# A change to a kernel

A Trainium2 kernel in Tile. Each change is traced through the code before it is run; then its result is given, and at the end why.

## The inputs

From the reference program:

~~~python
D_MODEL = 2048
BATCH = 1
SEQ = 256
DEPTH = 1
N_HEADS = 16
QK_NOPE_DIM = 128
ROPE_DIM = 64
V_HEAD_DIM = 128
Q_LORA_RANK = 512
KV_LORA_RANK = 512
MLA_WIDTH = N_HEADS * V_HEAD_DIM
CONV_WIDTH = D_MODEL
CONV_K = 3
ROPE_THETA = 10000.0
RMS_EPS = 1e-6
BLOCK_Q = 128
IN_SPLIT = [
    Q_LORA_RANK,
    KV_LORA_RANK,
    ROPE_DIM,
    MLA_WIDTH,
    CONV_WIDTH,
    CONV_WIDTH,
    CONV_WIDTH,
    CONV_WIDTH,
    D_MODEL,
    D_MODEL,
]
IN_TOTAL = sum(IN_SPLIT)
CHUNK = 64
N_META = 16
Q_BLOCK = 128
N_BRANCH = 2
BRANCH_WIDTH = D_MODEL // 2
HD_A = 128
H_A = BRANCH_WIDTH // HD_A
KV_A = H_A // 2
ROT_A = HD_A // 4
H_IDX = D_MODEL // 128
D_IDX = 64
ROT_IDX = D_IDX // 4
TOPK_MAX = 256
DK_B = 128
H_B = BRANCH_WIDTH // DK_B
DV_B = BRANCH_WIDTH // H_B
ROPE_THETA_2 = 500000.0
EPS = 1e-6
N_IN = sum(SPLIT_SIZES)
_drawn_inputs = setup_inputs
def setup_inputs(seed=0):
    out = dict(first_inputs(seed))
    for name, value in second_inputs(seed + 1).items():
        if name != "x":
            out[name + "_2"] = value
    return out
def setup_inputs(seed=0):
    import zlib
    import numpy as np
    out = dict(_drawn_inputs(seed))
    spreads = {}
    factors = {'q_a_norm_g': 8.0,
     'kv_a_norm_g': 8.0,
     'post_norm_g': 3.682,
     'hgrn_lb_logits_2': 8.0,
     'norm_g_2': 5.945,
     'q_norm_g_2': 8.0,
     'k_norm_g_2': 8.0,
     'idx_k_norm_g_2': 8.0,
     'hgrn_out_norm_g_2': 8.0}
    for name, (base, spread) in spreads.items():
        noise = np.random.default_rng([zlib.crc32(name.encode()), seed]).standard_normal(out[name].shape)
        drawn = base * np.exp(spread * noise) if base else spread * noise
        out[name] = __import__('jax').numpy.asarray(drawn.astype(out[name].dtype))
    for name, factor in factors.items():
        out[name] = (out[name] * factor).astype(out[name].dtype)
    return out
~~~

## The kernel

This version passes the check below. Parts that the changes do not touch are left out, as marked.

~~~python
from contextlib import ExitStack
import numpy as np
import concourse.bass as bass
import concourse.tile as tile
from concourse import mybir
import concourse._compat as _compat
def _warn_once_fixed(msg, *args, **kwargs):
    kwargs.pop("level", None)
    pass
_compat.warn_once_per_call_stack = _warn_once_fixed
_compat.log.warn_once_per_call_stack = _warn_once_fixed
try:
# ... lines 13 to 21 left out
OP = mybir.AluOpType
PSUM = bass.MemoryType.PSUM
EPS = 1e-6
T = 256
NM = 16
TK = T + NM
# ... lines 28 to 35 left out
    A = np.arange
# ... lines 37 to 122 left out
PLAN = _plan()
NCH = len(PLAN)
# ... lines 125 to 131 left out
_CST = {}
# ... lines 133 to 136 left out
NCST = _n
def _constants():
# ... lines 139 to 142 left out
    c[:, _CST["mask"]] = np.concatenate([causal, np.zeros((128, 128)), causal], axis=1)
# ... lines 144 to 146 left out
    tabs = np.zeros((4, 128, TK), np.float32)
    pos = np.arange(TK).astype(np.float32)
    for i, (rd, size) in enumerate(((32, 128), (16, 64))):
        inv = (500000.0 ** (-np.arange(0, rd, 2) / rd)).astype(np.float32)
        ang = inv[:, None] * pos[None]
        cs = np.ones((size, TK), np.float32)
        sn = np.zeros((size, TK), np.float32)
        cs[:rd] = np.tile(np.cos(ang), (2, 1))
        sn[:rd] = np.concatenate([-np.sin(ang), np.sin(ang)])
# ... lines 156 to 160 left out
        B = 1 << j
        t = np.array([b * 2 * B + B + o for b in range(64 // B) for o in range(B)])
        m = (s[:, None] // (2 * B) == t[None] // (2 * B)) & (s[:, None] % (2 * B) < B)
        lev[:, j] = np.tile(m, (1, 2))
# ... lines 165 to 175 stand in the diff
        self.done = {}
        self.credit = 0.0
        self.now = 0
    def add(self, cost, fn, *args, after=()):
        self.q.append((cost, fn, args, after))
    def mark(self, key):
        self.done[key] = self.now
    def pop(self, late=True):
        for n, (cost, fn, args, after) in enumerate(self.q[:8]):
            if all(k[1:] in self.done if k[0] == "~" else k in self.done and (late or self.done[k] < self.now)
                   for k in after):
                self.q.pop(n)
                self.credit -= cost
                fn(*args)
                self.mark((fn.__name__,) + args[:2])
                return True
        return False
    def run(self, budget):
        self.credit = min(self.credit + budget, budget)
        while self.credit > 0 and self.q and self.pop(False):
            pass
    def need(self, key):
        while key not in self.done:
            assert self.q and self.pop(), key
def body(ctx, tc, a):
    nc = tc.nc
    PE, V, A, G = nc.tensor, nc.vector, nc.scalar, nc.gpsimd
    const = ctx.enter_context(tc.tile_pool(name="const", bufs=1))
    wpool = ctx.enter_context(tc.tile_pool(name="weights", bufs=1))
    dpool = ctx.enter_context(tc.tile_pool(name="dram", bufs=1, space=bass.MemoryType.DRAM))
    fpool = ctx.enter_context(tc.tile_pool(name="fine", bufs=1))
# ... lines 207 to 218 stand in the diff
        return ppool.tile([128, 512], F32, name="sd", tag="sd", bufs=3)
    vec = const.tile([128, NVEC], F32, name="vec")
    A.dma_start(vec, a["vec"])
    cst = const.tile([128, NCST], F32, name="cst")
# ... lines 223 to 228 stand in the diff
    ones = cst[:, _CST["ones"]]
    raw, hi, lo = {}, {}, {}
    RAW = 4
    state = {"live": 0}
# ... lines 233 to 262 stand in the diff
        def put(self, src, sl=slice(None), scale=None):
            if scale is None:
                A.activation(self.h[:, sl], src, AF.Copy)
                V.tensor_sub(self.l[:, sl], src, self.h[:, sl].bitcast(F32))
            else:
                A.activation(self.h[:, sl], src, AF.Copy, scale=scale)
                V.scalar_tensor_tensor(self.l[:, sl], src, scale, self.h[:, sl].bitcast(F32),
                                       op0=OP.mult, op1=OP.subtract)
            return self
    def mm3(ps, i, ws, x, xs, first, last):
        wh, wl = hi[i][:, ws], lo[i][:, ws]
        PE.matmul(ps, wh, x.h[:, xs], start=first, stop=False)
        PE.matmul(ps, wh, x.l[:, xs], start=False, stop=False)
        PE.matmul(ps, wl, x.h[:, xs], start=False, stop=last)
    def mm_full(i, xs_list, sl=slice(0, T), half=None):
        ps = acc_bank()[:, :sl.stop - sl.start]
        nk = len(xs_list)
        for k in range(nk):
            if k == nk // 2 and half is not None:
                half()
            mm3(ps, i, slice(128 * k, 128 * k + 128), xs_list[k], sl, k == 0, k == nk - 1)
        return ps
    def mm_cols(i, xs_list, o, ncol):
        ps = acc_bank()[:, :T]
        nk = len(xs_list)
        for k in range(nk):
            mm3(ps, i, slice(ncol * k + 128 * o, ncol * k + 128 * o + 128), xs_list[k], slice(0, T),
                k == 0, k == nk - 1)
        return ps
    def rsqrt(out, v, y, u):
        A.activation(y, v, AF.Sqrt)
        V.reciprocal(y, y)
        V.tensor_mul(u, v, y)
# ... lines 296 to 301 stand in the diff
    rr = {}
    def x_dma(k):
        xin[k] = fine()
        nc.sync.dma_start(xin[k], a["xT"][:, 256 * k:256 * k + 256])
    def x_split(k):
        H1.append(Split().put(xin[k], scale=vc("pre_g", k)))
# ... lines 308 to 354 stand in the diff
        V.tensor_scalar(ang, ang, inv, None, op0=OP.mult)
        n = fine()
        big = 1.5 * 2.0 ** 23
        V.tensor_scalar(n, ang, 1.0 / (2 * np.pi), None, op0=OP.mult)
        V.tensor_scalar(n, n, big, None, op0=OP.add)
        V.tensor_scalar(n, n, big, None, op0=OP.subtract)
        c1 = 6.28125
        c2 = 0.0019350051879882812
        c3 = 2 * np.pi - c1 - c2
        for c in (c1, c2, c3):
# ... lines 365 to 370 stand in the diff
        ab = fine()
        A.activation(ab, ang, AF.Abs)
        V.tensor_scalar(ab, ab, -1.0, float(np.pi / 2), op0=OP.mult, op1=OP.add)
        A.activation(rr["cos"], ab, AF.Sin)
# ... lines 375 to 409 stand in the diff
        V.stream_shuffle(t[rows], ps, _swap(half))
        if g is None:
            V.tensor_mul(t[rows], t[rows], s)
            V.tensor_mul(out, ps, c)
        else:
            V.scalar_tensor_tensor(t[rows], t[rows], gs, s, op0=OP.mult, op1=OP.mult)
            V.scalar_tensor_tensor(out, ps, g, c, op0=OP.mult, op1=OP.mult)
        V.tensor_add(out, out, t[rows])
# ... lines 418 to 420 left out
    def krope_scale():
        V.tensor_mul(kr["k"], kr["k"], rr["r1"])
    KN, QN, QR, VV, PT, ATT = {}, {}, {}, {}, {}, {}
    SM = {}
    def attn_s1(h):
        ps = side_bank()[:, :384]
        e, half = h // 2, slice(64 * (h % 2), 64 * (h % 2) + 64)
        for t, sl, n in ((0, slice(0, 128), 128), (1, slice(128, 384), 256)):
            PE.matmul(ps[:, sl], QN[h][:, 128 * t:128 * t + 128], KN[h][:, :n], start=True, stop=False)
            PE.matmul(ps[:, sl], QR[e][half, 128 * t:128 * t + 128], kr["k"][half, :n], start=False, stop=True)
        p, m, sm = wide(384), col(2), col(2)
# ... lines 432 to 443 left out
        if h % 2:
            del QR[e]
    def attn_s2(h):
        ps = side_bank()[:, :384]
        for j in range(3):
            PE.transpose(ps[:, 128 * j:128 * j + 128], SM[h][:, 128 * j:128 * j + 128], ident)
        PT[h] = wide(384)
        A.activation(PT[h], ps, AF.Copy)
        del SM[h]
    def attn_s3(h):
        ps = side_bank()[:, :T]
        c = slice(128 * (h % 2), 128 * (h % 2) + 128)
# ... lines 456 to 459 left out
        A.activation(ATT[h], ps, AF.Copy)
        del PT[h]
        if h % 2:
            del VV[0, h // 2], VV[1, h // 2]
    for n in range(20):
        if 0 <= n - 3 < 16:
            side.add(0.3, attn_s3, n - 3, after=[("attn_s2", n - 3)])
# ... lines 467 to 484 stand in the diff
        V.scalar_tensor_tensor(U[f], u[:, 0:T], vc("cw0", f), U[f], op0=OP.mult, op1=OP.add)
    def silu(ps, r, n=T):
        z, s = fine(n), fine(n)
        V.tensor_mul(z, ps, r)
# ... lines 489 to 496 left out
    YC, YA, ACC, MG, OG, XT = [], [], {}, [], [], []
    def b_gate(f, ps):
        V.tensor_mul(U[f], ps, U[f])
        V.tensor_mul(U[f], U[f], rr["r1"])
    def z_conv(f, ps):
        z = silu(ps, rr["r1"])
        V.tensor_mul(z, z, U.pop(f))
        YC.append(Split().put(z))
    def g_conv(f, ps):
        tmp["g"] = gate(ps, rr["r1"])
    def o_conv(f, ps):
        ACC[f] = fine()
        V.tensor_mul(ACC[f], ps, tmp.pop("g"))
    def z_mla(h, ps):
        z = silu(ps, rr["r1"])
        V.tensor_mul(z, z, ATT.pop(h))
        YA.append(Split().put(z))
    def o_mla(f, ps):
        g = tmp.pop("g")
        V.tensor_mul(g, ps, g)
        V.tensor_add(g, g, ACC.pop(f))
        MG.append(Split().put(g))
    def out1(f, ps, s):
        sq = fine()
        A.activation(sq, ps, AF.Square)
        og = fine()
        if f < 15:
            A.activation(og, ps, AF.Copy, scale=vc("post_g", f))
        else:
            V.tensor_scalar(og, ps, vc("post_g", f), None, op0=OP.mult)
        OG.append(og)
        if f == 0:
            tmp["ss"] = sq
        elif f < 15:
# ... lines 531 to 539 stand in the diff
        return s
    def x_reload(f):
        t = fine()
        A.dma_start(t, a["xT"][:, 256 * f:256 * f + 256])
        XT.append(t)
    H2 = []
    XS = slice(NM, TK)
    meta = {}
    tabs = []
    def meta_load():
        meta["T"] = fine()
        A.dma_start(meta["T"], a["metaT"])
    def tab_load():
        for i in range(4):
            t = fine(TK)
# ... lines 555 to 571 stand in the diff
        H2.append(s)
    def h2_scaled(q):
        for k in range(4 * q, 4 * q + 4):
            G.tensor_tensor(XT[k], XT[k], rr["s"], op=OP.mult)
    def h2_put(ks, scale=False):
        def low(k):
            V.scalar_tensor_tensor(H2[k].l[:, XS], OG[k], vc("g2", k), H2[k].h[:, XS].bitcast(F32),
                                   op0=OP.mult, op1=OP.subtract)
        last = None
        for k in ks:
            if scale:
                V.tensor_mul(XT[k], XT[k], rr["s"])
            V.tensor_add(OG[k], XT[k], OG[k])
            A.activation(H2[k].h[:, XS], OG[k], AF.Copy, scale=vc("g2", k))
            if last is not None:
                low(last)
            last = k
# ... lines 589 to 616 stand in the diff
        V.reciprocal(t, t)
        rr["sinv"] = t
    def x1_make(k0):
        for k in range(k0, k0 + 4):
            G.tensor_tensor(OG[k], OG[k], rr["sinv"], op=OP.mult)
            nc.sync.dma_start(x1_dram[:, 256 * k:256 * k + 256], OG[k])
            OG[k] = None
    def x1_load(f):
        OG[f] = fine()
        A.dma_start(OG[f], x1_dram[:, 256 * f:256 * f + 256])
    ki, QI, WI = {}, {}, {}
    def kiw_evac(ps):
        ki["k"], ki["w"], ki["sq"] = fine(TK), fine(T), fine(TK)
        A.activation(ki["sq"][:64], ps[:64], AF.Square)
# ... lines 631 to 646 stand in the diff
        for t in range(2):
            PE.transpose(ps[:, 16 * t:16 * t + 16], ki["w"][64:80, 128 * t:128 * t + 128], ident[64:80, 64:80])
        w = col(32)
        for t in range(2):
            V.tensor_scalar(w[:, 16 * t:16 * t + 16], ps[:, 16 * t:16 * t + 16], rr["R2c2"][:, t:t + 1], IDX_SCALE,
                            op0=OP.mult, op1=OP.mult)
        WI["w"] = w
    def qi_evac(t, ps):
        QI[t] = fine()
        rotate(ps, 8, tabs[2][:, NM:], tabs[3][:, NM:], QI[t])
    NK0 = NM + 128
    BOTH = ((0, slice(0, NK0), NK0), (1, slice(NK0, NK0 + TK), TK))
    sel = {}
    def idx_head(h):
        ps = side_bank()[:, :NK0 + TK]
        half = slice(64 * (h % 2), 64 * (h % 2) + 64)
        for t, sl, n in BOTH:
            PE.matmul(ps[:, sl], QI[h // 2][half, 128 * t:128 * t + 128], ki["k"][half, :n], start=True, stop=True)
        r = wide(NK0 + TK)
        A.activation(r, ps, AF.Relu)
        w = WI["w"]
        if h == 0:
            sel["s"] = wide(NK0 + TK)
        for t, sl, n in BOTH:
            wc = w[:, 16 * t + h:16 * t + h + 1]
            if h == 0:
                V.tensor_scalar(sel["s"][:, sl], r[:, sl], wc, None, op0=OP.mult)
            else:
                V.scalar_tensor_tensor(sel["s"][:, sl], r[:, sl], wc, sel["s"][:, sl], op0=OP.mult, op1=OP.add)
        if h % 2:
            del QI[h // 2]
# ... lines 678 to 681 left out
    def sel_round(r):
        s = sel["s"]
        for t, sl, n in BOTH:
            m8 = col(8)
            V.max(m8, s[:, sl])
            V.match_replace(s[:, sl], m8, s[:, sl], TAKEN)
    def sel_pen():
        s = sel["s"]
        V.tensor_scalar(s, s, -2e38, NEG, op0=OP.is_gt, op1=OP.mult)
    KA, Q2, V2, VM2, OA, fq = {}, {}, {}, {}, {}, {}
    def ka_evac(h, ps):
# ... lines 693 to 707 stand in the diff
        rotate(ps, 16, tabs[0][:, NM:], tabs[1][:, NM:], Q2[h], T, vc("qn_g"), vc("qn_gs"))
    def q2_stat(h):
        ps = side_bank()[:, :2]
        for t in range(2):
# ... lines 712 to 718 stand in the diff
        V.tensor_scalar(c, c, 1.0 / 128, EPS, op0=OP.mult, op1=OP.add)
        rsqrt(c, c, col(16), col(16))
        for t in range(2):
            V.tensor_scalar(c[:, t:16:2], c[:, t:16:2], rr["R2c"][:, t:t + 1], DSA_SCALE, op0=OP.mult, op1=OP.mult)
        fq["n"] = col(16)
        V.tensor_scalar(fq["n"], c, -1.0, None, op0=OP.mult)
    def va_evac(g, ps):
        V2[g] = fine(TK)
        V.tensor_mul(V2[g], ps, rr["R2"])
    def to_rows(src, store, mstore, key, mcol):
        ps = side_bank()[:, :384]
        for j, c0 in enumerate((NM, NM + 128, 0)):
            PE.transpose(ps[:, 128 * j:128 * j + 128], src[:, c0:c0 + 128], ident)
        store[key] = fine()
        A.activation(store[key], ps[:, :256], AF.Copy)
        mk = (key // 2)
        if key % 2 == 0:
            mstore[mk] = fine(T, F32, NM)
        A.activation(mstore[mk][:, mcol:mcol + 128], ps[:NM, 256:384], AF.Copy)
# ... lines 738 to 741 left out
        ps = side_bank()[:, :NK0 + TK]
# ... lines 743 to 759 left out
    def dsa_2(h):
        p = PA.pop(h)
        ps, pm = side_bank()[:, :384], side_bank()[:, :256]
        for j, c0 in enumerate((NM, NK0 + NM, NK0 + NM + 128)):
            PE.transpose(ps[:, 128 * j:128 * j + 128], p[:, c0:c0 + 128], ident)
        for j, c0 in enumerate((0, NK0)):
            PE.transpose(pm[:, 128 * j:128 * j + 128], p[:, c0:c0 + 128], ident)
        w, wm = wide(384), fine(T, F32, NM)
        A.activation(w, ps, AF.Copy)
        A.activation(wm, pm[:NM], AF.Copy)
        PTA[h] = (w, wm)
    def dsa_3(h):
        w, wm = PTA.pop(h)
        g = h // 2
        ps = side_bank()[:, :T]
# ... lines 775 to 778 left out
        OA[h] = fine()
        A.activation(OA[h], ps, AF.Copy)
        if h % 2:
# ... lines 782 to 787 stand in the diff
        l0, l1 = vec[:, _VEC["lb0"]], vec[:, _VEC["lb1"]]
        m, e0, e1 = col(8), col(8), col(8)
        V.tensor_tensor(m, l0, l1, op=OP.max)
# ... lines 791 to 795 left out
        V.reciprocal(m, m)
        V.tensor_mul(e0, e0, m)
        V.tensor_scalar(e1, e0, -1.0, 1.0, op0=OP.mult, op1=OP.add)
        lb["l"], lb["o"] = e0, e1
    def fb_evac(h, ps):
        z = fine(TK)
        V.tensor_mul(z, ps, rr["R2"])
        A.activation(z, z, AF.Sigmoid)
        V.tensor_scalar(z, z, lb["o"][:, h:h + 1], lb["l"][:, h:h + 1], op0=OP.mult, op1=OP.add)
        FB[h] = z
    def qb_evac(h, ps):
        QB[h] = silu(ps, rr["R2x"])
    def ib_evac(h, ps):
        VB[h] = fine(TK)
        V.tensor_mul(VB[h], ps, rr["R2"])
# ... lines 811 to 843 left out
        ps = side_bank()
# ... lines 845 to 863 left out
        ps = side_bank()
# ... lines 865 to 881 left out
        ps = side_bank()
# ... lines 883 to 888 left out
    def hg_meta(p):
        hs = (2 * p, 2 * p + 1)
        for h in hs:
            ps = side_bank()[:NM, :T]
            PE.matmul(ps, KS[h][:, :NM], QB[h], start=True, stop=True)
            AM[h] = fine(T, F32, NM)
            A.activation(AM[h], ps, AF.Copy)
            del KS[h], QB[h], FB[h], TP[h]
    def hg_out(h):
        p = h // 2
        ps = side_bank()[:, :T]
        PE.matmul(ps, VBM[p][:, 128 * (h % 2):128 * (h % 2) + 128], AM.pop(h), start=True, stop=False,
                  skip_group_check=True)
        at, v = AT.pop(h), VB.pop(h)
# ... lines 903 to 906 left out
        OB[h] = fine()
        A.activation(OB[h], ps, AF.Copy)
        stat["o", h] = fine()
        A.activation(stat["o", h], ps, AF.Square)
# ... lines 911 to 925 stand in the diff
        if h not in Y2B:
            side.need(("ob_norm", h))
            Y2B[h] = Split().put(YB.pop(h))
    def zb_evac(h, ps):
        ZB[h] = silu(ps, rr["R2x"])
    def za_evac(h, ps):
        z = silu(ps, rr["R2x"])
        side.need(("dsa_3", h))
        V.tensor_mul(z, z, OA.pop(h))
        Y2A[h] = Split().put(z)
    G2 = {}
    def gate2(n, f, ps):
        G2[n, f] = gate(ps, rr["R2x"])
    def branch(n, f, ps):
        g = G2.pop((n, f))
# ... lines 941 to 943 left out
        else:
            V.tensor_add(g, g, ACC.pop(f))
            MG.append(Split().put(g))
    def out2(f, ps):
        y = OG[f]
        V.tensor_add(y, ps, y)
        eng = nc.sync if f % 2 else nc.scalar
# ... lines 951 to 971 stand in the diff
            add(0.4, va_rows, g, after=[("v_a", g)] + ([("~", "va_rows", g - 1)] if g % 2 else []))
        for n in range(11):
            if 0 <= n - 3 < 8:
                add(0.2, dsa_3, n - 3, after=[("dsa_2", n - 3), ("va_rows", (n - 3) // 2)])
            if 0 <= n - 1 < 8:
                add(0.4, dsa_2, n - 1, after=[("dsa_1", n - 1)])
            if n < 8:
                add(1.3, dsa_1, n, after=[("~", "sel_pen"), ("~", "q2_scale"), ("ka_scale", 3)])
        for p0 in (0, 2):
            for p in (p0, p0 + 1):
                for h in (2 * p, 2 * p + 1):
                    add(0.4, ib_rows, h, after=[("i_b", h)] + ([("~", "ib_rows", h - 1)] if h % 2 else []))
                add(3.0, hg_init, p, after=[("q_b", 2 * p + 1)])
            last = {p: [("hg_init", p)] for p in (p0, p0 + 1)}
            steps = [(1.4, hg_diag, ())] + [(1.5, hg_level, (j,)) for j in range(7)]
            steps += [(0.4, hg_cross, ()), (0.4, hg_meta, ())]
            for c, fn, args in steps:
                for p in (p0, p0 + 1):
                    add(c, fn, p, *args, after=last[p])
                    last[p] = [(fn.__name__, p) + args]
# ... lines 992 to 999 stand in the diff
            mm3(banks[o], i, slice(512 * k + 128 * o, 512 * k + 128 * o + 128), xs_list[4 * q + k], sl,
                q == 0 and k == 0, q == 3 and k == 3)
        for j in range(16):
            if q < 3:
                one(j % 4, j // 4)
            else:
                one(j // 4, j % 4)
    banks = None
# ... lines 1008 to 1015 stand in the diff
            if q == 0:
                for k in range(12, 16):
                    x_reload(k)
                h2_scaled(1)
                h2_put(range(4), True)
            if q < 3:
                h2_put(range(4 * q + 4, 4 * q + 8))
# ... lines 1023 to 1029 stand in the diff
            if key[1] == 0:
                banks = [acc_bank()[:, :T] for _ in range(4)]
            group(i, key[1], H1, [T] * 4, banks)
            if key[1] == 3:
                for t in range(4):
                    lora_evac(banks[t], "qa_g", t, QA, "qa")
        elif kind == "c_kv":
            lora_evac(mm_full(i, H1), "kva_g", key[1], KV, "kv")
        elif kind == "k_rope":
            krope_evac(mm_full(i, H1))
        elif kind in ("c_in", "c_gate", "b_gate", "z_conv", "g_conv", "z_mla", "g_mla"):
            fn = {"c_in": c_in, "c_gate": c_gate, "b_gate": b_gate, "z_conv": z_conv, "g_conv": g_conv,
                  "z_mla": z_mla, "g_mla": g_conv}[kind]
            fn(key[1], mm_full(i, H1))
        elif kind in ("kn", "qn", "qr"):
            src, r = (KV, "kv") if kind == "kn" else (QA, "qa")
            for o in range(4):
                ps = mm_cols(i, src, o, 512)
                if kind == "qr":
                    e = 4 * key[1] + o
                    QR[e] = fine()
                    rotate(ps, 16, rr["cq"], rr["sq"], QR[e])
# ... lines 1052 to 1055 left out
        elif kind == "v":
            g = key[1]
            for t in range(2):
# ... lines 1059 to 1065 left out
                for u in range(2):
                    VV[t, 2 * g + u] = fine()
                    A.activation(VV[t, 2 * g + u], ps[:, 256 * u:256 * u + 256], AF.Copy,
                                 scale=rr["kvc"][:, t:t + 1])
# ... lines 1070 to 1092 left out
        elif kind in ("k_a", "v_a", "f_b", "i_b"):
            {"k_a": ka_evac, "v_a": va_evac, "f_b": fb_evac, "i_b": ib_evac}[kind](
                key[1], mm_full(i, H2, slice(0, TK)))
        elif kind in ("q_i", "q2", "q_b", "z_a", "z_b"):
            {"q_i": qi_evac, "q2": q2_evac, "q_b": qb_evac, "z_a": za_evac, "z_b": zb_evac}[kind](
                key[1], mm_full(i, H2, XS))
        elif kind == "gate":
# ... lines 1100 to 1103 left out
        elif kind == "branch":
# ... lines 1105 to 1114 left out
        elif kind == "out2":
            out2(key[1], mm_full(i, MG))
        side.mark(key if isinstance(key, tuple) else (key,))
        del hi[i], lo[i]
# ... lines 1119 to 1133 stand in the diff
            f = key[1]
            if f == 0:
                meta_load()
            elif f == 1:
                lb_make()
# ... lines 1139 to 1146 stand in the diff
        side.run(2.8 - COST.get(kind, 0.5))
_ARRAYS = ("wts", "xT", "metaT", "pos", "vec", "cst", "tabs", "lev")
def _layout(i):
    g = {k: np.asarray(v) for k, v in i.items()}
# ... lines 1151 to 1153 left out
    wts = np.empty((NCH, 128, 2048), np.float32)
    for n, (_, w, r0, K, cols) in enumerate(PLAN):
        b = ws[w][r0:r0 + K][:, cols]
        wts[n] = b.reshape(K // 128, 128, len(cols)).transpose(1, 0, 2).reshape(128, 2048)
# ... lines 1158 to 1160 left out
    meta = g["meta_tokens_2"]
# ... lines 1162 to 1165 left out
    parts = [fm(g["pre_norm_g"], 16), fm(g["post_norm_g"], 16), fm(g["norm_g_2"][0], 16), fm(g["conv_w"][0], 16),
# ... lines 1167 to 1169 left out
    cst, tabs, lev = _constants()
# ... lines 1171 to 1194 left out
~~~

## The check

Each version is built for the chip and then run in the instruction-level simulator with its race detector on. The run must end, and the outputs must be finite and agree with the reference within bounds. A version can fail by a data race, a semaphore race, a deadlock, NaN or inf, wrong values, a read of memory that it has not written, or a refusal by the build. The simulator fills memory that was never written with NaN and refuses most reads of bytes that still belong to an earlier tile. Tile gives a tile its slot at its first write; tiles of one tag take their slots in the order in which the code first writes them, while other ready work may be reordered; a deadlock over slots is found when the kernel is built.

## Change 1, to the kernel above

~~~diff
--- before.py
+++ after.py
@@ -165,11 +165,11 @@
     return c, tabs, lev.reshape(128, 7 * 128)
 def _swap(half):
     return [(i + half) % (2 * half) if i < 2 * half else i for i in range(32)]
-COST = {"c_in": 0.4, "c_gate": 1.8, "kn": 1.4, "qn": 1.4, "qr": 7.0, "v": 0.0, "b_gate": 0.8, "z_conv": 1.6, "k_a": 1.8,
+COST = {"c_in": 0.0, "c_gate": 2.1, "kn": 1.4, "qn": 1.4, "qr": 7.0, "v": 0.0, "b_gate": 0.8, "z_conv": 1.6, "k_a": 1.8,
         "q_i": 1.6, "q2": 1.8, "v_a": 0.4, "i_b": 0.4, "f_b": 0.7, "q_b": 0.8, "z_b": 0.8, "z_a": 1.6, "gate": 0.4,
         "branch": 1.4, "out1": 0.0}
-NEEDS = {"c_in": [("row_stats",)], "k_rope": [("rope_tables",)], "kn": [("lora_sum", "kv")],
-         "qn": [("lora_sum", "qa")], "qr": [("q_tables",)], "v": [("kv_col",)]}
+NEEDS = {"c_gate": [("row_spread",)], "k_rope": [("rope_tables",)], "kn": [("lora_spread", "kv")],
+         "qn": [("lora_spread", "qa")], "qr": [("q_tables",)], "v": [("lora_sum", "kv")]}
 class _Side:
     def __init__(self):
         self.q = []
@@ -207,12 +207,13 @@
     ppool = ctx.enter_context(tc.tile_pool(name="psum", bufs=1, space=PSUM))
     ctx.enter_context(tc.manual_schedule())
     NFINE = 100
+    WARM = 9
     def fine(cols=T, dt=F32, rows=128):
         return fpool.tile([rows, cols], dt, name="f", tag="f", bufs=NFINE)
     def wide(cols):
         return fpool.tile([128, cols], F32, name="w", tag="w", bufs=5)
     def col(n, rows=128):
-        return fpool.tile([rows, n], F32, name="c", tag="c", bufs=8)
+        return fpool.tile([rows, n], F32, name="c", tag="c", bufs=20)
     def acc_bank():
         return ppool.tile([128, 512], F32, name="mm", tag="mm", bufs=5)
     def side_bank():
@@ -223,6 +224,11 @@
     eps = const.tile([128, 1], F32, name="eps")
     V.memset(eps, EPS)
     A.activation(const.tile([128, 1], F32, name="warm"), eps, AF.Copy)
+    warm = const.tile([128, 128], F32, name="warm_pe")
+    V.memset(warm, 0.0)
+    ps = side_bank()
+    for _ in range(WARM):
+        PE.matmul(ps[:, :128], warm, warm, start=True, stop=True)
     def vc(key, j=0, rows=128):
         return vec[:rows, _VEC[key].start + j:_VEC[key].start + j + 1]
     ident = cst[:, _CST["ident"]]
@@ -233,30 +239,42 @@
     loads = []
     def raw_tile(dt=F32):
         return wpool.tile([128, 2048], dt, name="raw", tag="raw", bufs=RAW)
-    def w_dma(i):
-        raw[i] = raw_tile()
-        nc.sync.dma_start(raw[i], a["wts"][i])
+    PARTS = {0: 4, 1: 4, 2: 2, 3: 2, 4: 2}
+    def w_part(i, p):
+        n = 2048 // PARTS.get(i, 1)
+        return slice(p * n, p * n + n)
+    def w_dma(i, p=0):
+        if p == 0:
+            raw[i] = raw_tile()
+        s = w_part(i, p)
+        nc.sync.dma_start(raw[i][:, s], a["wts"][i, :, s])
     def pump():
         while loads and state["live"] + loads[0][0] <= RAW:
             n, fn, args = loads.pop(0)
             state["live"] += n
             fn(*args)
-    def w_hi(i):
-        if i < NCH:
+    def hi_part(i, p):
+        if p == 0:
             hi[i] = wpool.tile([128, 2048], F32R, name="hi", tag="hi", bufs=4)
-            A.activation(hi[i], raw[i], AF.Copy)
-    def lo_part(i, p, n):
+        s = w_part(i, p)
+        A.activation(hi[i][:, s], raw[i][:, s], AF.Copy)
+    def lo_part(i, p):
         if p == 0:
             lo[i] = wpool.tile([128, 2048], F32R, name="lo", tag="lo", bufs=3)
-        s = slice(p * 2048 // n, (p + 1) * 2048 // n)
+        s = w_part(i, p)
         V.tensor_sub(lo[i][:, s], raw[i][:, s], hi[i][:, s].bitcast(F32))
-        if p == n - 1:
+        if p == PARTS.get(i, 1) - 1:
             del raw[i]
             state["live"] -= 1
             pump()
+    def w_hi(i):
+        if i < NCH:
+            for p in range(PARTS.get(i, 1)):
+                hi_part(i, p)
     def w_lo(i):
         if i < NCH:
-            lo_part(i, 0, 1)
+            for p in range(PARTS.get(i, 1)):
+                lo_part(i, p)
     class Split:
         def __init__(self, cols=T):
             self.h, self.l = fine(cols, F32R), fine(cols, F32R)
@@ -296,6 +314,23 @@
         V.tensor_mul(u, u, y)
         V.tensor_scalar(u, u, -0.5, 1.5, op0=OP.mult, op1=OP.add)
         V.tensor_mul(out, y, u)
+    def col_sums(ps, src, starts):
+        k = src.shape[0]
+        for j, c0 in enumerate(starts):
+            PE.matmul(ps[:, j:j + 1], src[:, c0:c0 + 128], ones[:k, 0:1], start=True, stop=True)
+    def diag(cols, n=T):
+        d = fine(n)
+        if n == T:
+            tiles = ((0, 0, 128), (1, 128, 128))
+        else:
+            tiles = ((0, 256, NM), (1, 128, 128), (2, 0, 128))
+        for j, c0, w in tiles:
+            V.tensor_scalar(d[:, c0:c0 + w], ident[:, 128 - w:], cols[:, j:j + 1], None, op0=OP.mult)
+        return d
+    def rows(d, n=T):
+        ps = side_bank()[:, :n]
+        PE.matmul(ps, ones, d, start=True, stop=True)
+        return ps
     side = _Side()
     H1, XR = [], []
     xin = {}
@@ -308,47 +343,46 @@
     def x_square(k):
         A.activation(xin[k], xin[k], AF.Square)
     def x_sum(k0):
-        V.tensor_add(xin[k0], xin[k0], xin[k0 + 1])
-        V.tensor_add(xin[k0 + 2], xin[k0 + 2], xin[k0 + 3])
-        V.tensor_add(xin[k0], xin[k0], xin[k0 + 2])
-        if k0:
-            V.tensor_add(xin[0], xin[0], xin[k0])
-    def w_dma_part(i, p, n):
-        if p == 0:
-            raw[i] = raw_tile()
-        s = slice(p * 2048 // n, (p + 1) * 2048 // n)
-        nc.sync.dma_start(raw[i][:, s], a["wts"][i, :, s])
-    for k in range(4):
-        loads += [(0, x_dma, (k,)), (1 if k == 0 else 0, w_dma_part, (0, k, 4))]
-    for p in range(2):
-        loads += [(0, x_dma, (4 + 2 * p,)), (0, x_dma, (5 + 2 * p,)), (1 - p, w_dma_part, (1, p, 2))]
+        for k in range(max(k0, 1), k0 + 4):
+            G.tensor_tensor(xin[0], xin[0], xin[k], op=OP.add)
     pos_i = fine(T, I32)
-    for q in (2, 3):
-        if q == 3:
-            loads += [(0, nc.sync.dma_start, (cst, a["cst"])),
-                      (0, nc.sync.dma_start, (pos_i, a["pos"].to_broadcast([128, T])))]
-        loads += [(0, x_dma, (4 * q + j,)) for j in range(4)] + [(1, w_dma, (q,))]
-    loads += [(1, w_dma, (i,)) for i in range(4, NCH)]
+    for q in range(4):
+        n = PARTS[q]
+        for p in range(n):
+            xs = [(0, x_dma, (4 * q + j,)) for j in range(4 * p // n, 4 * (p + 1) // n)]
+            w = [(1 if p == 0 else 0, w_dma, (q, p))]
+            loads += w + xs if q == 0 else xs + w
+    loads += [(1, w_dma, (4, 0)), (0, w_dma, (4, 1)), (1, w_dma, (5,)), (0, nc.sync.dma_start, (cst, a["cst"])),
+              (0, nc.sync.dma_start, (pos_i, a["pos"].to_broadcast([128, T])))]
+    loads += [(1, w_dma, (i,)) for i in range(6, NCH)]
     pump()
-    for i, parts in ((0, 4), (1, 2)):
-        hi[i] = wpool.tile([128, 2048], F32R, name="hi", tag="hi", bufs=4)
-        for p in range(parts):
-            for k in range(4 * i + 4 * p // parts, 4 * i + 4 * (p + 1) // parts):
+    for q in range(3):
+        n = PARTS[q]
+        for p in range(n):
+            if q == 0:
+                hi_part(q, p)
+            for k in range(4 * q + 4 * p // n, 4 * q + 4 * (p + 1) // n):
                 x_split(k)
-            s = slice(p * 2048 // parts, (p + 1) * 2048 // parts)
-            A.activation(hi[i][:, s], raw[i][:, s], AF.Copy)
-            lo_part(i, p, parts)
-    w_hi(2)
+            if q > 0:
+                hi_part(q, p)
+            lo_part(q, p)
+    X2 = (0, 128)
+    dg = {}
     def row_stats():
-        ps = side_bank()[:, :T]
-        PE.matmul(ps, ones, xin[0], start=True, stop=True)
+        ps = side_bank()[:, :2]
+        col_sums(ps, xin[0], X2)
         xin.clear()
-        v = fine()
+        v, u, rr["c1"], rr["c1sq"] = col(2), col(2), col(2), col(2)
         V.tensor_scalar(v, ps, 1.0 / 2048, EPS, op0=OP.mult, op1=OP.add)
+        rsqrt(rr["c1"], v, rr["c1sq"], u)
+        V.tensor_mul(rr["c1sq"], rr["c1"], rr["c1"])
+        dg["r1"] = diag(rr["c1"])
+    def row_spread():
+        ps = rows(dg.pop("r1"))
         rr["r1"], rr["r1sq"] = fine(), fine()
-        rsqrt(rr["r1"], v, fine(), fine())
-        A.activation(rr["r1sq"], rr["r1"], AF.Square)
-    def rope_tables():
+        A.activation(rr["r1"], ps, AF.Copy)
+        A.activation(rr["r1sq"], ps, AF.Square)
+    def rope_angle():
         inv = cst[:, _CST["inv"]]
         ang = fine()
         V.tensor_copy(ang, pos_i)
@@ -365,6 +399,9 @@
             V.scalar_tensor_tensor(ang, n, -c, ang, op0=OP.mult, op1=OP.add)
         V.tensor_scalar(ang, ang, float(np.float32(np.pi)) - 2.0 ** -21, -(float(np.float32(np.pi)) - 2.0 ** -21),
                         op0=OP.min, op1=OP.max)
+        rr["ang"] = ang
+    def rope_tables():
+        ang = rr.pop("ang")
         rr["sin"], rr["cos"] = fine(), fine()
         A.activation(rr["sin"], ang, AF.Sin)
         V.tensor_scalar(rr["sin"], rr["sin"], cst[:, _CST["sign"]], None, op0=OP.mult)
@@ -375,35 +412,33 @@
     QA, KV = [], []
     stat = {}
     def lora_evac(ps, gain, t, out, key):
-        s = Split().put(ps, scale=vc(gain, t))
+        s = Split()
         out.append(s)
+        A.activation(s.h, ps, AF.Copy, scale=vc(gain, t))
         sq = fine()
         A.activation(sq, ps, AF.Square)
+        V.scalar_tensor_tensor(s.l, ps, vc(gain, t), s.h.bitcast(F32), op0=OP.mult, op1=OP.subtract)
         if t == 0:
             stat[key] = sq
         else:
             V.tensor_add(stat[key], stat[key], sq)
     def lora_sum(key):
-        ps = side_bank()[:, :T]
-        PE.matmul(ps, ones, stat[key], start=True, stop=True)
-        stat[key] = ps
-        t = fine()
-        V.scalar_tensor_tensor(t, stat[key], 1.0 / 512, rr["r1sq"], op0=OP.mult, op1=OP.mult)
+        ps = side_bank()[:, :2]
+        col_sums(ps, stat.pop(key), X2)
+        t, u, c = col(2), col(2), col(2)
+        V.scalar_tensor_tensor(t, ps, 1.0 / 512, rr["c1sq"], op0=OP.mult, op1=OP.mult)
         V.tensor_scalar(t, t, EPS, None, op0=OP.add)
-        rsqrt(t, t, fine(), fine())
+        rsqrt(t, t, c, u)
+        V.tensor_mul(c, t, rr["c1"])
+        rr[key + "c"] = c
+        dg[key] = diag(c)
+    def lora_spread(key):
         rr[key] = fine()
-        V.tensor_mul(rr[key], t, rr["r1"])
-        del stat[key]
+        A.activation(rr[key], rows(dg.pop(key)), AF.Copy)
     def q_tables():
         rr["cq"], rr["sq"] = fine(), fine()
         V.tensor_mul(rr["cq"], rr["cos"], rr["qa"])
         V.tensor_mul(rr["sq"], rr["sin"], rr["qa"])
-    def kv_col():
-        ps = side_bank()[:, :2]
-        for t in range(2):
-            PE.matmul(ps[:, t:t + 1], rr["kv"][:, 128 * t:128 * t + 128], ident[:, 0:1], start=True, stop=True)
-        rr["kvc"] = col(2)
-        V.tensor_copy(rr["kvc"], ps)
     kr = {}
     def rotate(ps, half, c, s, out, n=T, g=None, gs=None, rows=slice(0, 128)):
         t = fine(n)
@@ -467,18 +502,19 @@
         if 0 <= n - 1 < 16:
             side.add(0.3, attn_s2, n - 1, after=[("attn_s1", n - 1)])
         if n < 16:
-            side.add(1.4, attn_s1, n, after=[("v", n // 4), ("kv_col",), ("krope_scale",)])
+            side.add(1.4, attn_s1, n, after=[("v", n // 4), ("lora_sum", "kv"), ("krope_scale",)])
     U = {}
     tmp = {}
     def c_in(f, ps):
         t = fine()
         A.activation(t, ps, AF.Copy)
-        V.tensor_mul(t, t, rr["r1sq"])
         tmp["ci"] = t
     def c_gate(f, ps):
         u = fine(T + 2)
         V.memset(u[:, 0:2], 0.0)
-        V.tensor_mul(u[:, 2:], ps, tmp.pop("ci"))
+        t = tmp.pop("ci")
+        V.tensor_mul(t, t, rr["r1sq"])
+        V.tensor_mul(u[:, 2:], ps, t)
         U[f] = fine()
         V.tensor_scalar(U[f], u[:, 2:], vc("cw2", f), None, op0=OP.mult)
         V.scalar_tensor_tensor(U[f], u[:, 1:T + 1], vc("cw1", f), U[f], op0=OP.mult, op1=OP.add)
@@ -531,9 +567,9 @@
             V.tensor_add(tmp["ss"], tmp["ss"], sq)
         else:
             PE.matmul(s, ones, sq, start=False, stop=True)
-            rr["v"], rr["s"] = fine(), fine()
+            rr["s"] = fine()
             A.activation(rr["s"], s, AF.Sqrt, scale=1.0 / 2048, bias=eps)
-            V.tensor_scalar(rr["v"], s, EPS / 2048, EPS * EPS, op0=OP.mult, op1=OP.add)
+            V.tensor_scalar(meta["eps"][:, NM:], s, EPS / 2048, EPS * EPS, op0=OP.mult, op1=OP.add)
     def out1_sum():
         s = side_bank()[:, :T]
         PE.matmul(s, ones, tmp.pop("ss"), start=True, stop=False)
@@ -555,17 +591,12 @@
             A.dma_start(t, a["tabs"][i])
             tabs.append(t)
     def meta_stats():
-        sq, v = fine(), col(NM)
+        sq = fine()
         A.activation(sq, meta["T"], AF.Square)
-        V.tensor_reduce(v, sq.rearrange("p (k t) -> p t k", t=NM), axis=mybir.AxisListType.X, op=OP.add)
-        meta["v"] = v
-    def meta_scale():
-        ps = side_bank()[:, :NM]
-        PE.matmul(ps, ones, meta["v"], start=True, stop=True)
-        v = col(NM)
-        V.tensor_scalar(v, ps, 1.0 / 2048, EPS, op0=OP.mult, op1=OP.add)
-        rr["R2"] = fine(TK)
-        rsqrt(rr["R2"][:, :NM], v, col(NM), col(NM))
+        meta["sum"], meta["eps"] = fine(TK), fine(TK)
+        V.tensor_reduce(meta["sum"][:, :NM], sq.rearrange("p (k t) -> p t k", t=NM), axis=mybir.AxisListType.X,
+                        op=OP.add)
+        V.memset(meta["eps"][:, :NM], EPS)
     def h2_meta(k):
         s = Split(TK)
         s.put(meta["T"][:, NM * k:NM * k + NM], slice(0, NM), scale=vc("g2", k))
@@ -589,28 +620,30 @@
         low(last)
     def h2_square(q):
         for k in range(4 * q, 4 * q + 4):
-            A.activation(XT[k], OG[k], AF.Square)
-            if k:
-                G.tensor_tensor(XT[0], XT[0], XT[k], op=OP.add)
-    def r2_scale():
-        ps = side_bank()[:, :T]
-        PE.matmul(ps, ones, XT[0], start=True, stop=True)
+            if k == 0:
+                A.activation(meta["sum"][:, NM:], OG[k], AF.Square)
+            else:
+                A.activation(XT[k], OG[k], AF.Square)
+                G.tensor_tensor(meta["sum"][:, NM:], meta["sum"][:, NM:], XT[k], op=OP.add)
+    K4 = (NM, NM + 128, 128, 0)
+    KEYS = slice(1, 4)
+    def r2_cols():
+        ps = side_bank()[:, :8]
+        col_sums(ps, meta.pop("sum"), K4)
+        e = meta.pop("eps")
+        for j, c0 in enumerate(K4):
+            PE.matmul(ps[:, 4 + j:5 + j], e[:, c0:c0 + 128], ident[:, 0:1], start=True, stop=True)
         XT.clear()
-        R2 = rr["R2"]
-        t = fine()
-        V.scalar_tensor_tensor(t, ps, 1.0 / 2048, rr.pop("v"), op0=OP.mult, op1=OP.add)
-        A.activation(t, t, AF.Sqrt)
-        V.reciprocal(R2[:, NM:], t)
-        rr["R2sq"] = fine(TK)
-        V.tensor_mul(rr["R2sq"], R2, R2)
-        rr["R2x"] = R2[:, NM:]
-    def r2_col():
-        ps = side_bank()[:, :2]
-        for t in range(2):
-            PE.matmul(ps[:, t:t + 1], rr["R2x"][:, 128 * t:128 * t + 128], ident[:, 0:1], start=True, stop=True)
-        rr["R2c"], rr["R2c2"] = col(2), col(2)
-        V.tensor_copy(rr["R2c"], ps)
+        v, u, rr["R2c"], rr["R2c2"] = col(4), col(4), col(4), col(4)
+        V.tensor_copy(u, ps[:, 4:])
+        V.scalar_tensor_tensor(v, ps[:, :4], 1.0 / 2048, u, op0=OP.mult, op1=OP.add)
+        rsqrt(rr["R2c"], v, rr["R2c2"], u)
         V.tensor_mul(rr["R2c2"], rr["R2c"], rr["R2c"])
+        dg["R2"] = diag(rr["R2c"][:, KEYS], TK)
+    def r2_rows():
+        rr["R2"] = fine(TK)
+        A.activation(rr["R2"], rows(dg.pop("R2"), TK), AF.Copy)
+        rr["R2x"] = rr["R2"][:, NM:]
     x1_dram = dpool.tile([128, 16 * T], F32, name="x1")
     def x1_inv():
         t = rr.pop("s")
@@ -631,16 +664,25 @@
         A.activation(ki["w"][64:80], ps[64:80, NM:], AF.Copy)
         rotate(ps[:64], 8, tabs[2][:64], tabs[3][:64], ki["k"][:64], TK, vc("ik_g", 0, 64), vc("ik_gs", 0, 64),
                slice(0, 64))
+    def key_cols(c, n, width):
+        r2 = rr["R2c"][:, KEYS][:, None, :].to_broadcast([128, n, 3])
+        sq = rr["R2c2"][:, KEYS][:, None, :].to_broadcast([128, n, 3])
+        v = c.rearrange("p (n t) -> p n t", t=3)
+        V.tensor_mul(v, v, sq)
+        V.tensor_scalar(c, c, 1.0 / width, EPS, op0=OP.mult, op1=OP.add)
+        rsqrt(c, c, col(3 * n), col(3 * n))
+        V.tensor_mul(v, v, r2)
+    def ki_cols():
+        ps = side_bank()[:, :3]
+        col_sums(ps, ki.pop("sq")[:64], K4[1:])
+        c = col(3)
+        V.tensor_copy(c, ps)
+        key_cols(c, 1, 64)
+        dg["ki"] = diag(c, TK)
     def ki_scale():
-        ps = side_bank()[:, :TK]
-        PE.matmul(ps, ones[:64], ki["sq"][:64], start=True, stop=True)
-        t = fine(TK)
-        V.scalar_tensor_tensor(t, ps, 1.0 / 64, rr["R2sq"], op0=OP.mult, op1=OP.mult)
-        V.tensor_scalar(t, t, EPS, None, op0=OP.add)
-        rsqrt(t, t, fine(TK), fine(TK))
-        V.tensor_mul(t, t, rr["R2"])
+        ps = rows(dg.pop("ki"), TK)
         k = ki["k"]
-        V.tensor_mul(k[:64], k[:64], t[:64])
+        V.tensor_mul(k[:64], k[:64], ps[:64])
         A.activation(k[64:], k[:64], AF.Copy)
     def wi_make():
         ps = side_bank()[:, :32]
@@ -693,15 +735,18 @@
         KA[h], stat["k", h] = fine(TK), fine(TK)
         A.activation(stat["k", h], ps, AF.Square)
         rotate(ps, 16, tabs[0], tabs[1], KA[h], TK, vc("kn_g"), vc("kn_gs"))
+    def ka_cols():
+        ps = side_bank()[:, :12]
+        for h in range(4):
+            col_sums(ps[:, 3 * h:3 * h + 3], stat.pop(("k", h)), K4[1:])
+        c = col(12)
+        V.tensor_copy(c, ps)
+        key_cols(c, 4, 128)
+        rr["kac"] = c
+    def ka_diag(h):
+        dg["ka", h] = diag(rr["kac"][:, 3 * h:3 * h + 3], TK)
     def ka_scale(h):
-        sq = stat.pop(("k", h))
-        ps = side_bank()[:, :TK]
-        PE.matmul(ps, ones, sq, start=True, stop=True)
-        V.scalar_tensor_tensor(sq, ps, 1.0 / 128, rr["R2sq"], op0=OP.mult, op1=OP.mult)
-        V.tensor_scalar(sq, sq, EPS, None, op0=OP.add)
-        rsqrt(sq, sq, fine(TK), fine(TK))
-        V.tensor_mul(sq, sq, rr["R2"])
-        V.tensor_mul(KA[h], KA[h], sq)
+        V.tensor_mul(KA[h], KA[h], rows(dg.pop(("ka", h)), TK))
     def q2_evac(h, ps):
         Q2[h], fq[h] = fine(), fine()
         A.activation(fq[h], ps, AF.Square)
@@ -712,7 +757,7 @@
             PE.matmul(ps[:, t:t + 1], fq[h][:, 128 * t:128 * t + 128], ones[:, 0:1], start=True, stop=True)
         if h == 0:
             fq["c"] = col(16)
-        V.tensor_mul(fq["c"][:, 2 * h:2 * h + 2], ps, rr["R2c2"])
+        V.tensor_mul(fq["c"][:, 2 * h:2 * h + 2], ps, rr["R2c2"][:, :2])
         del fq[h]
     def q2_scale():
         c = fq["c"]
@@ -782,6 +827,7 @@
             del V2[g]
         if h % 4 == 3:
             del VM2[g // 2]
+    obs = {}
     FB, QB, VB, VBM, KS, TP, AT, AX, AM, OB, ZB = ({} for _ in range(11))
     lb = {}
     def lb_make():
@@ -911,15 +957,21 @@
         if h % 2:
             del AX[p], VBM[p]
     def ob_stat(h):
-        ps = side_bank()[:, :T]
-        PE.matmul(ps, ones, stat["o", h], start=True, stop=True)
-        V.tensor_scalar(stat["o", h], ps, 1.0 / 128, EPS, op0=OP.mult, op1=OP.add)
+        if h % 4 == 0:
+            obs[h // 4] = col(8)
+        ps = side_bank()[:, :2]
+        col_sums(ps, stat.pop(("o", h)), X2)
+        V.tensor_scalar(obs[h // 4][:, 2 * (h % 4):2 * (h % 4) + 2], ps, 1.0 / 128, EPS, op0=OP.mult, op1=OP.add)
+    def ob_cols(g):
+        c = obs[g]
+        rsqrt(c, c, col(8), col(8))
+    def ob_diag(h):
+        dg["ob", h] = diag(obs[h // 4][:, 2 * (h % 4):2 * (h % 4) + 2])
     Y2A, Y2B, YB = {}, {}, {}
     def ob_norm(h):
-        t = stat.pop(("o", h))
-        A.activation(t, t, AF.Sqrt)
-        V.reciprocal(t, t)
-        V.scalar_tensor_tensor(t, OB.pop(h), vc("hg"), t, op0=OP.mult, op1=OP.mult)
+        ps = rows(dg.pop(("ob", h)))
+        t = OB.pop(h)
+        V.scalar_tensor_tensor(t, t, vc("hg"), ps, op0=OP.mult, op1=OP.mult)
         V.tensor_mul(t, t, ZB.pop(h))
         YB[h] = t
     def y_split(h):
@@ -951,21 +1003,25 @@
         eng.dma_start(a["out"][:, 256 * f:256 * f + 256], y)
     def plan_second():
         add = side.add
-        add(2.8, r2_scale, after=[("kiq", 3)])
-        add(5.5, ki_scale, after=[("r2_scale",)])
-        add(0.3, r2_col, after=[("r2_scale",)])
-        add(0.3, wi_make, after=[("r2_col",)])
-        add(1.7, x1_inv, after=[("r2_scale",)])
+        add(2.0, r2_cols, after=[("kiq", 3)])
+        add(0.2, r2_rows, after=[("r2_cols",)])
+        add(2.0, ki_cols, after=[("r2_cols",)])
+        add(0.6, ki_scale, after=[("ki_cols",)])
+        add(0.3, wi_make, after=[("r2_cols",)])
+        add(1.7, x1_inv, after=[("r2_cols",)])
         for k in range(0, 16, 4):
             add(0.1, x1_make, k, after=[("~", "x1_inv")])
+        add(2.0, ka_cols, after=[("r2_cols",)] + [("k_a", h) for h in range(4)])
         for h in range(4):
-            add(5.5, ka_scale, h, after=[("r2_scale",), ("k_a", h)])
+            add(0.4, ka_diag, h, after=[("ka_cols",)])
+        for h in range(4):
+            add(0.5, ka_scale, h, after=[("ka_diag", h)])
         for h in range(16):
             add(0.6, idx_head, h, after=[("ki_scale",), ("wi_make",), ("q_i", 7)] + ([("~", "idx_head", h - 1)] if h else []))
         add(0.2, sel_bound, after=[("~", "idx_head", 15)])
         for h in range(8):
             add(1.2, sel_round, h, after=[("~", "sel_bound",)] + ([("~", "sel_round", h - 1)] if h else []))
-            add(0.2, q2_stat, h, after=[("q2", h), ("r2_col",)] + ([("~", "q2_stat", 0)] if h else []))
+            add(0.2, q2_stat, h, after=[("q2", h), ("r2_cols",)] + ([("~", "q2_stat", 0)] if h else []))
         add(0.8, q2_scale, after=[("~", "q2_stat", h) for h in range(8)])
         add(0.4, sel_pen, after=[("~", "sel_round", 7)])
         for g in range(4):
@@ -992,8 +1048,12 @@
             for h in range(2 * p0, 2 * p0 + 4):
                 add(0.6, hg_out, h, after=[("hg_meta", h // 2), ("ib_rows", 2 * (h // 2) + 1)])
             for h in range(2 * p0, 2 * p0 + 4):
-                add(0.3, ob_stat, h, after=[("hg_out", h)])
-                add(2.8, ob_norm, h, after=[("ob_stat", h), ("z_b", h)])
+                add(0.2, ob_stat, h, after=[("hg_out", h)])
+            add(1.5, ob_cols, p0 // 2, after=[("~", "ob_stat", h) for h in range(2 * p0, 2 * p0 + 4)])
+            for h in range(2 * p0, 2 * p0 + 4):
+                add(0.4, ob_diag, h, after=[("~", "ob_cols", p0 // 2)])
+            for h in range(2 * p0, 2 * p0 + 4):
+                add(0.9, ob_norm, h, after=[("ob_diag", h), ("z_b", h)])
     def group(i, q, xs_list, widths, banks):
         def one(o, k):
             sl = slice(0, widths[o]) if widths[o] == TK or xs_list[0].h.shape[1] == T else slice(NM, TK)
@@ -1008,8 +1068,8 @@
     for i, (key, _, _, _, _) in enumerate(PLAN):
         kind = key if isinstance(key, str) else key[0]
         side.now = i
-        if kind == "q_a" and key[1] < 2:
-            for k in range(4 * key[1] + 8, 4 * key[1] + 12):
+        if kind == "q_a" and key[1] == 0:
+            for k in range(12, 16):
                 x_split(k)
         if kind == "kiq":
             q = key[1]
@@ -1023,7 +1083,8 @@
             if q < 2:
                 h2_scaled(q + 2)
         w_hi(i + 3)
-        w_lo(i + 2)
+        if i > 0:
+            w_lo(i + 2)
         for k in NEEDS.get(kind, ()):
             side.need(k)
         if kind == "q_a":
@@ -1119,15 +1180,19 @@
         if kind == "q_a":
             for k in range(4 * key[1], 4 * key[1] + 4):
                 x_square(k)
+            x_sum(4 * key[1])
             if key[1] == 3:
-                side.q[:0] = [(1.9, x_sum, (4 * j,), [("q_a", 3)]) for j in range(4)] + [
-                    (4.0, row_stats, (), [("x_sum", 12)]),
-                    (4.5, lora_sum, ("qa",), [("~", "row_stats"), ("c_kv", 1)]),
-                    (3.8, rope_tables, (), [("q_a", 3)]),
-                    (4.5, lora_sum, ("kv",), [("~", "row_stats"), ("c_kv", 3)]),
-                    (0.8, q_tables, (), [("~", "lora_sum", "qa"), ("~", "rope_tables")]),
-                    (0.2, kv_col, (), [("lora_sum", "kv"), ("c_in", 3)]),
-                    (0.4, krope_scale, (), [("k_rope",), ("~", "row_stats")])]
+                side.q[:0] = [
+                    (2.2, row_stats, (), [("c_kv", 1)]),
+                    (0.2, row_spread, (), [("row_stats",)]),
+                    (3.0, rope_angle, (), [("~", "row_spread")]),
+                    (1.0, rope_tables, (), [("rope_angle",)]),
+                    (2.2, lora_sum, ("qa",), [("row_stats",)]),
+                    (0.2, lora_spread, ("qa",), [("lora_sum", "qa")]),
+                    (2.2, lora_sum, ("kv",), [("row_stats",), ("c_kv", 3)]),
+                    (0.2, lora_spread, ("kv",), [("lora_sum", "kv")]),
+                    (0.8, q_tables, (), [("~", "lora_spread", "qa"), ("~", "rope_tables")]),
+                    (0.4, krope_scale, (), [("k_rope",), ("~", "row_spread")])]
         elif kind == "kiq":
             h2_square(key[1])
         elif kind == "out1":
@@ -1139,8 +1204,6 @@
                 lev_load()
             elif f == 4:
                 meta_stats()
-            elif f == 5:
-                meta_scale()
             if 5 <= f < 13:
                 h2_meta(2 * f - 10)
                 h2_meta(2 * f - 9)
~~~

### Trace

1. The hunks in order:
 - COST and NEEDS: new keys `row_spread` and `lora_spread`.
 - Pools: tag "c" goes from 8 to 20 bufs. A const tile `warm_pe` [128,128] F32 is added, with 9 matmuls into one "sd" bank.
 - Weights: `PARTS` splits the DMA, hi and lo work on tags raw(4), hi(4) and lo(3).
 - Helpers: `col_sums`, `diag` and `rows` (columns, diagonal, ones matmul).
 - x statistics: `x_sum` moves to GpSimd. Load order and prologue change. `row_stats` splits in two, `rope_angle` is split off, lora statistics use columns and `kv_col` goes.
 - `c_in`/`c_gate`: the `r1sq` multiply moves.
 - Second layer: `meta["sum"]`, `meta["eps"]`, `r2_cols`, `r2_rows`, `key_cols`, `ki_cols`, `ka_cols`, `ka_diag`, `ob_cols` and `ob_diag`, plus their side entries and main-loop calls.

2. Raw slots. The first pump issues weights 0 to 3 (live 4) with all 16 x tiles, and stops at `(1, w_dma, (4, 0))`. Prologue q=0 ends with `lo_part(0,3)`, giving live 3, so both parts of weight 4 go out. q=1 releases weight 5, `cst` and `pos_i`. q=2 releases weight 6. At i=0 `w_hi(3)` finds raw 3, and `if i > 0` skips `w_lo(2)`, already done. At i=1 `w_hi(4)` takes the hi slot used by chunk 0, whose matmuls come earlier, and `w_lo(3)` takes lo slot 0. A mid-loop trip i=10 has hi 13 and lo 12, the usual distance. On the sync queue the DMA that waits for raw 0 stands behind everything q=0 needs. No cycle.

3. Is `cst` read too early? The prologue reads only `vec`. `ones` and `ident` are first read in `row_stats`, queued after q_a 3. The cst DMA is traced earlier, so the dependency exists.

4. `x_sum`: k0=0 adds k=1..3, k0=4 adds 4..7, and k0=12 adds 12..15. `x_square` of those four is issued immediately before, and `x_split` of 12..15 runs at q_a 0. All operands are in SBUF, legal for GpSimd, and each core reads only its own partitions. Closed.

5. `diag(…, TK)`: K4[1:] = (144, 128, 0). Tile (0,256,16) uses `ident[:, 112:]`, whose diagonal sits at partitions 112..127. Column 0 there holds tokens 144+112..144+127 = 256..271, which match. Tiles (1,128) and (2,0) match starts 128 and 0. `ones` times the diagonal puts each value on every partition. All 272 columns are written.

6. `r2_cols`: `meta["sum"]` gets columns 0..15 from the reduce and 16..271 from the k=0 square, with 15 GpSimd adds. `meta["eps"]` gets 0..15 by memset and 16.. in `out1` f=15. The matmul with `ident[:,0:1]` picks partition 0, where the value is replicated. The result is sum/2048 + eps, the same quantity as before. `rsqrt(rr["R2c"], v, rr["R2c2"], u)` overwrites `u` only after v was formed. Each column has its own start=True: bits are cleared while data remain, and none of these groups accumulates over a second matmul. Fine.

7. Operand rules. `V.scalar_tensor_tensor(v, ps[:, :4], …, u)` has one PSUM input. `KA[h]` times `rows(...)` has one, and so has `ob_norm`. `u` was first copied out of PSUM. `key_cols` broadcasts [128,n,3] with the partition dim in front, and viewing c (12 columns) as (n t) matches `ps[:, 3*h:3*h+3]`.

8. Keys. Before `need(("row_spread",))` is reached, `row_stats` has been issued, after c_kv 1. `lora_sum` reads c1sq, made in `row_stats`. `krope_scale` reads r1 behind `("~","row_spread")`. Ten entries face a window of 8, and the front ones drain first. Readers of `R2sq` in omitted lines cannot be checked; printed ones are replaced.

9. Is there room in tag "c"? Long holders are c1, c1sq, kvc, R2c, R2c2, w, fq c, fq n, kac, obs 0 and 1, and lb l and o. That is 13 at most, with temporaries below 20. No slot cycle appears.

10. Does SBUF hold it? Bytes per partition:
 - f: widest `fine(TK)` = 272·4 = 1088, times 100 = 108800.
 - raw 4·8192 = 32768, hi 32768, lo 3·8192 = 24576. Together with f: 198912.
 - w: `wide(NK0 + TK)` = (144+272)·4 = 1664, times 5 = 8320. Sum 207232.
 - c: widest `col(32)` = 128 B. Before 8·128 = 1024, now 20·128 = 2560.
 - cst: mask 384, ident 128 and ones 128 columns give at least 2560, plus inv and sign 8.
 - vec: pre_g, post_g, g2, cw0..2 are 96 columns, the two lora gains 8, seven single gains, lb 16: 127 columns = 508.
 - eps and warm 8; `warm_pe` 512, new.

11. Totals. Before: 207232 + 1024 + 2568 + 508 + 8 = 211340. After: 211340 + 1536 + 512 = 213388. The Trainium skill's SBUF page gives 224 KiB active less 16 KiB of DMA-descriptor scratch, about 208 KiB = 212992. Before leaves 1652 bytes; the growth is 2048, so the new sum is 396 over. Padding can only add to it.

12. Could the sum be too high? The mask is a concatenation of three 128-wide blocks. `ones` must be 128 wide as the stationary operand of `rows`. `col(32)` stands in `wi_make`. No tag lost bufs and NFINE stays 100. With vec cut to the 96 certain columns the sum is still 213264. Only a smaller scratch reserve, set in unprinted lines, would make room.

13. Weighing: data flow, slots, keys and operands all close. The one thing left is allocation, which would be met first, at build, on every schedule. If the reserve is the ordinary 16 KiB, the build should refuse for lack of SBUF. If it is smaller, the version should pass, its riskiest access being the shifted diagonal, closed by `ident[:, 128 - w:]`. The forecast is a refusal by the build, with real doubt about the exact limit.

Verdict before the run: the build refuses it (chance of passing: 42 in 100).

### Result

The version was refused by the build.

~~~text
ValueError: Not enough space for pool "fine" with 116.875 kb per partition, max_allocated=0 in MemoryType.SB. There was 115.375 kb per partition left
  Pool allocated at kernel.py:206
  line 1253, in kernel: with ExitStack() as ctx:
~~~

## Trying a fix

Steps 10 and 11 found this. Pool "fine" asks for 116.875 kb, their f, w and c sums (119680 bytes); 115.375 kb is left, so 1536 bytes are missing. Most columns need 64 bytes, yet `col(32)` makes all 20 cost 128; `warm_pe` holds 512 after its only use.

~~~diff
--- before.py
+++ after.py
@@ -214,5 +214,7 @@
         return fpool.tile([128, cols], F32, name="w", tag="w", bufs=5)
     def col(n, rows=128):
-        return fpool.tile([rows, n], F32, name="c", tag="c", bufs=20)
+        if n > 16:
+            return fpool.tile([rows, n], F32, name="cw", tag="cw", bufs=2)
+        return fpool.tile([rows, n], F32, name="c", tag="c", bufs=18)
     def acc_bank():
         return ppool.tile([128, 512], F32, name="mm", tag="mm", bufs=5)
@@ -225,5 +227,5 @@
     V.memset(eps, EPS)
     A.activation(const.tile([128, 1], F32, name="warm"), eps, AF.Copy)
-    warm = const.tile([128, 128], F32, name="warm_pe")
+    warm = fine(128)
     V.memset(warm, 0.0)
     ps = side_bank()
~~~

The pool now asks for 108800 + 8320 + 18·64 + 2·128 = 118528 bytes, and dropping `warm_pe` raises the space left to 118656, so 128 bytes stay free. The warm tile takes one of 100 "f" slots only at the start. New risks are 18 small column slots against about 13 long holders, unprinted wide columns sharing two slots, and a fault in slots or data that the refusal hid. Chance of passing: 77 in 100.

The patched version passed the check.

The patched version passed, not run on a chip: the pools fit and no slot deadlock appeared. The run tests neither hunk alone nor the 128 spare bytes; by the same sums neither hunk is enough alone, since the column split would still be 384 bytes short and the `warm` change 1024. The patch cures the fault for the check. It keeps 20 column slots in all: 18 for columns of at most 16 and two for wider ones, so the two kinds no longer share. `wide(128)` for `warm` would free the same 512 bytes. "Most columns need 64 bytes" is inexact: printed ones except `col(32)` need at most 64.

## Why change 1 failed

The message gives the rule that decides the case: the pools together must fit the partition. Every slot of a tag has the size of its widest tile, so raising `bufs` multiplies that width even for two-column tiles. Before the change, tag "c" had `bufs=8` and `warm_pe` did not exist, which left an implied margin of 512 bytes.

On a chip. The build refuses this version, so no program exists and nothing reaches a chip.

The trace in hindsight. The forecast was right. Steps 10 and 11 decided it: the sums for f, w and c are exact, and so is the growth of 2048 B.

Step 11's "Before leaves 1652 bytes" is false: the message implies 512. Its "396 over" is really 1536, because 1140 B outside the pool were missed, if the reserve is the 16 KiB that step 11 took. Most of those bytes rested on left-out lines. Step 9's "13 at most" rightly omits the column kept by `rr[key + "c"] = c` for `qa`, which nothing reads after `diag(c)`. It is below 20, and 12 without `w`, below the 18 slots that the patched version keeps for narrow columns.

The result settles step 13's doubt whether a smaller reserve would make room: it did not.

To carry over. When a change raises `bufs` on a tag, multiply the increase by that tag's widest tile, add every new const tile, and compare with the space left; here one `col(32)` set the size of all twenty slots.
